# Ordering in the expert-weighting step of the PEER phase, and its interplay with the routing pipeline

A Trainium2 kernel in raw Bass, reviewed for correctness before it was run.

## The reference

~~~python
import math
import jax, jax.numpy as jnp
from jax import lax
import numpy as np
D_MODEL = 1024
BATCH = 1
SEQ = 1024
DEPTH = 1
DEC_BATCH = 8
DEC_SEQ = 16
PAST_LEN = 256
CHUNK = 64
Q_BLOCK = 128
RET_HEADS = 8
RET_HD = 64
FOX_HEADS = 8
FOX_HD = 64
D_RET = RET_HEADS * RET_HD
D_FOX = FOX_HEADS * FOX_HD
D_MIX = D_RET + D_FOX
IN_COLS = 4 * D_RET + 3 * D_FOX + FOX_HEADS
SPLITS = [D_RET, 2 * D_RET, 3 * D_RET, 4 * D_RET, 4 * D_RET + D_FOX, 4 * D_RET + 2 * D_FOX, 4 * D_RET + 3 * D_FOX]
ROPE_BASE = 10000.0
N_KEYS = 128
N_EXPERTS = N_KEYS * N_KEYS
PEER_HEADS = 8
PEER_DKEY = 256
PEER_HALF = PEER_DKEY // 2
PEER_TOPK = 16
PEER_BLOCK = 128
EPS = 1e-6
kernel_name = 'retention_fox_peer_streaming_step'
F32 = jnp.float32
def rms_norm(x, g):
    xf = x.astype(F32)
    y = xf * lax.rsqrt(jnp.mean(xf * xf, axis=-1, keepdims=True) + EPS)
    return (y * g.astype(F32)).astype(x.dtype)
def rotary(x, pos):
    half = x.shape[-1] // 2
    inv = ROPE_BASE ** (-jnp.arange(half, dtype=F32) / half)
    ang = pos.astype(F32)[:, None] * inv[None, :]
    cos = jnp.cos(ang)[None, :, None, :]
    sin = jnp.sin(ang)[None, :, None, :]
    x1 = x[..., :half].astype(F32)
    x2 = x[..., half:].astype(F32)
    return jnp.concatenate([x1 * cos - x2 * sin, x1 * sin + x2 * cos], axis=-1)
def project(h, w_in, b_f, fox_qn_g, fox_kn_g, pos):
    b, t, _ = h.shape
    z = jnp.einsum('btd,dc->btc', h, w_in)
    rq, rk, rv, rg, fq, fk, fv, ff = jnp.split(z, SPLITS, axis=-1)
    rq = rotary(rq.reshape(b, t, RET_HEADS, RET_HD), pos)
    rk = rotary(rk.reshape(b, t, RET_HEADS, RET_HD), pos) * (RET_HD ** -0.5)
    rv = rv.reshape(b, t, RET_HEADS, RET_HD).astype(F32)
    fq = rms_norm(fq.reshape(b, t, FOX_HEADS, FOX_HD), fox_qn_g)
    fk = rms_norm(fk.reshape(b, t, FOX_HEADS, FOX_HD), fox_kn_g)
    fv = fv.reshape(b, t, FOX_HEADS, FOX_HD)
    logf = jax.nn.log_sigmoid(ff.astype(F32) + b_f.astype(F32))
    return rq, rk, rv, rg, fq, fk, fv, logf
def retention(q, k, v, s0):
    b, t, h, _ = q.shape
    blen = min(CHUNK, t)
    n = t // blen
    lg = jnp.log1p(-(2.0 ** (-5.0 - jnp.arange(h, dtype=F32))))
    idx = jnp.arange(blen, dtype=F32)
    dist = idx[:, None] - idx[None, :]
    intra = jnp.where(dist[None] >= 0, jnp.exp(lg[:, None, None] * jnp.maximum(dist, 0.0)[None]), 0.0)
    q_dec = jnp.exp(lg[None, :] * (idx[:, None] + 1.0))
    k_dec = jnp.exp(lg[None, :] * (blen - 1.0 - idx[:, None]))
    s_dec = jnp.exp(lg * blen)
    def to_chunks(a):
        return a.reshape(b, n, blen, h, a.shape[-1]).transpose(1, 0, 2, 3, 4)
    def step(s, inp):
        qc, kc, vc = inp
        sc = jnp.einsum('blhd,bmhd->bhlm', qc, kc) * intra[None]
        o = (jnp.einsum('bhlm,bmhe->blhe', sc, vc)
             + jnp.einsum('blhd,bhde->blhe', qc, s) * q_dec[None, :, :, None])
        s = s * s_dec[None, :, None, None] + jnp.einsum('blhd,blhe->bhde', kc * k_dec[None, :, :, None], vc)
        return s, o
    s, o = lax.scan(step, s0, (to_chunks(q), to_chunks(k), to_chunks(v)))
    o = o.transpose(1, 0, 2, 3, 4).reshape(b, t, h, -1)
    return o, s
def fox_block(q, k, v, cq, ck, qpos, kpos):
    logits = jnp.einsum('bqhd,bkhd->bhqk', q, k).astype(F32) * (FOX_HD ** -0.5)
    logits = logits + (cq.transpose(0, 2, 1)[..., :, None] - ck.transpose(0, 2, 1)[..., None, :])
    mask = kpos[None, :] <= qpos[:, None]
    logits = jnp.where(mask[None, None], logits, -jnp.inf)
    p = jax.nn.softmax(logits, axis=-1)
    return jnp.einsum('bhqk,bkhd->bqhd', p.astype(v.dtype), v)
def fox_prompt(q, k, v, logf):
    b, t, h, d = q.shape
    c = jnp.cumsum(logf, axis=1)
    pos = jnp.arange(t)
    nb = t // Q_BLOCK
    qb = q.reshape(b, nb, Q_BLOCK, h, d).transpose(1, 0, 2, 3, 4)
    cqb = c.reshape(b, nb, Q_BLOCK, h).transpose(1, 0, 2, 3)
    pb = pos.reshape(nb, Q_BLOCK)
    out = lax.map(lambda a: fox_block(a[0], k, v, a[1], c, a[2], pos), (qb, cqb, pb))
    return out.transpose(1, 0, 2, 3, 4).reshape(b, t, h, d)
def fox_sample(q, k, v, logf, ck, cv, clogf):
    p = ck.shape[1]
    t = q.shape[1]
    k_all = jnp.concatenate([ck.astype(k.dtype), k], axis=1)
    v_all = jnp.concatenate([cv.astype(v.dtype), v], axis=1)
    c = jnp.cumsum(jnp.concatenate([clogf.astype(F32), logf], axis=1), axis=1)
    kpos = jnp.arange(p + t)
    qpos = p + jnp.arange(t)
    return fox_block(q, k_all, v_all, c[:, p:], c, qpos, kpos)
def combine(ro, rg, fo, ret_out_g, fox_out_g, w_out, dtype):
    b, t = rg.shape[:2]
    r = rms_norm(ro, ret_out_g).reshape(b, t, D_RET) * jax.nn.silu(rg.astype(F32))
    f = rms_norm(fo, fox_out_g).reshape(b, t, D_FOX)
    m = jnp.concatenate([r.astype(dtype), f.astype(dtype)], axis=-1)
    return jnp.einsum('btc,cd->btd', m, w_out)
def peer_tokens(x, wq, keys, u, v):
    n = x.shape[0]
    q = jnp.einsum('nd,dc->nc', x, wq).reshape(n, PEER_HEADS, 2, PEER_HALF)
    s1 = jnp.einsum('nhd,hkd->nhk', q[:, :, 0], keys[0]).astype(F32)
    s2 = jnp.einsum('nhd,hkd->nhk', q[:, :, 1], keys[1]).astype(F32)
    v1, i1 = lax.top_k(s1, PEER_TOPK)
    v2, i2 = lax.top_k(s2, PEER_TOPK)
    cand = (v1[..., :, None] + v2[..., None, :]).reshape(n, PEER_HEADS, PEER_TOPK * PEER_TOPK)
    cv, ci = lax.top_k(cand, PEER_TOPK)
    e = (jnp.take_along_axis(i1, ci // PEER_TOPK, axis=-1) * N_KEYS
         + jnp.take_along_axis(i2, ci % PEER_TOPK, axis=-1))
    g = jax.nn.softmax(cv, axis=-1)
    ue = u[e]
    ve = v[e]
    act = jax.nn.gelu(jnp.einsum('nd,nhkd->nhk', x, ue).astype(F32))
    w = (g * act).astype(x.dtype)
    return jnp.einsum('nhk,nhkd->nd', w, ve)
def peer(x, wq, keys, u, v):
    b, t, d = x.shape
    flat = x.reshape(-1, d)
    n = flat.shape[0]
    if n % PEER_BLOCK == 0 and n > PEER_BLOCK:
        blocks = flat.reshape(n // PEER_BLOCK, PEER_BLOCK, d)
        out = lax.map(lambda xb: peer_tokens(xb, wq, keys, u, v), blocks)
    else:
        out = peer_tokens(flat, wq, keys, u, v)
    return out.reshape(b, t, d)
def layer(x, pos, s0, past, norm1_g, w_in, b_f, fox_qn_g, fox_kn_g, ret_out_g, fox_out_g,
          w_out, norm2_g, peer_wq, peer_keys, peer_u, peer_v):
    h = rms_norm(x, norm1_g)
    rq, rk, rv, rg, fq, fk, fv, logf = project(h, w_in, b_f, fox_qn_g, fox_kn_g, pos)
    ro, s_new = retention(rq, rk, rv, s0)
    if past is None:
        fo = fox_prompt(fq, fk, fv, logf)
    else:
        fo = fox_sample(fq, fk, fv, logf, past[0], past[1], past[2])
    x = x + combine(ro, rg, fo, ret_out_g, fox_out_g, w_out, x.dtype)
    x = x + peer(rms_norm(x, norm2_g), peer_wq, peer_keys, peer_u, peer_v)
    return x, fk, fv, logf, s_new.astype(x.dtype)
def setup_inputs(seed: int = 0) -> dict:
    key = jax.random.key(seed)
    ks = jax.random.split(key, 20)
    nrm = jax.random.normal
    return {
        'x_prompt': nrm(ks[0], (BATCH, SEQ, D_MODEL), F32),
        'x_sample': nrm(ks[1], (DEC_BATCH, DEC_SEQ, D_MODEL), F32),
        'cache_fox_k': nrm(ks[2], (DEPTH, DEC_BATCH, PAST_LEN, FOX_HEADS, FOX_HD), F32),
        'cache_fox_v': nrm(ks[3], (DEPTH, DEC_BATCH, PAST_LEN, FOX_HEADS, FOX_HD), F32),
        'cache_fox_logf': jax.nn.log_sigmoid(2.0 + nrm(ks[4], (DEPTH, DEC_BATCH, PAST_LEN, FOX_HEADS), F32)),
        'state_ret': 0.5 * nrm(ks[5], (DEPTH, DEC_BATCH, RET_HEADS, RET_HD, RET_HD), F32),
        'norm1_g': 1.0 + 0.02 * nrm(ks[6], (DEPTH, D_MODEL), F32),
        'w_in': nrm(ks[7], (DEPTH, D_MODEL, IN_COLS), F32) * (D_MODEL ** -0.5),
        'b_f': 2.0 + 0.5 * nrm(ks[8], (DEPTH, FOX_HEADS), F32),
        'fox_qn_g': 1.0 + 0.02 * nrm(ks[9], (DEPTH, FOX_HEADS, FOX_HD), F32),
        'fox_kn_g': 1.0 + 0.02 * nrm(ks[10], (DEPTH, FOX_HEADS, FOX_HD), F32),
        'ret_out_g': 1.0 + 0.02 * nrm(ks[11], (DEPTH, RET_HEADS, RET_HD), F32),
        'fox_out_g': 1.0 + 0.02 * nrm(ks[12], (DEPTH, FOX_HEADS, FOX_HD), F32),
        'w_out': nrm(ks[13], (DEPTH, D_MIX, D_MODEL), F32) * (D_MIX ** -0.5),
        'norm2_g': 1.0 + 0.02 * nrm(ks[14], (DEPTH, D_MODEL), F32),
        'peer_wq': nrm(ks[15], (DEPTH, D_MODEL, PEER_HEADS * PEER_DKEY), F32) * (D_MODEL ** -0.5),
        'peer_keys': nrm(ks[16], (DEPTH, 2, PEER_HEADS, N_KEYS, PEER_HALF), F32) * (PEER_HALF ** -0.5),
        'peer_u': nrm(ks[17], (DEPTH, N_EXPERTS, D_MODEL), F32) * (D_MODEL ** -0.5),
        'peer_v': nrm(ks[18], (DEPTH, N_EXPERTS, D_MODEL), F32) * (PEER_HEADS ** -0.5),
    }
def reference(x_prompt, x_sample, cache_fox_k, cache_fox_v, cache_fox_logf, state_ret,
              norm1_g, w_in, b_f, fox_qn_g, fox_kn_g, ret_out_g, fox_out_g, w_out, norm2_g,
              peer_wq, peer_keys, peer_u, peer_v):
    y_p = x_prompt
    y_s = x_sample
    pos_p = jnp.arange(x_prompt.shape[1])
    pos_s = PAST_LEN + jnp.arange(x_sample.shape[1])
    kp_l, vp_l, lp_l, sp_l = [], [], [], []
    ks_l, vs_l, ls_l, ss_l = [], [], [], []
    for l in range(DEPTH):
        w = (norm1_g[l], w_in[l], b_f[l], fox_qn_g[l], fox_kn_g[l], ret_out_g[l], fox_out_g[l],
             w_out[l], norm2_g[l], peer_wq[l], peer_keys[l], peer_u[l], peer_v[l])
        s0_p = jnp.zeros((x_prompt.shape[0], RET_HEADS, RET_HD, RET_HD), F32)
        y_p, kp, vp, lp, sp = layer(y_p, pos_p, s0_p, None, *w)
        past = (cache_fox_k[l], cache_fox_v[l], cache_fox_logf[l])
        y_s, kk, vv, ll, ss = layer(y_s, pos_s, state_ret[l].astype(F32), past, *w)
        kp_l.append(kp); vp_l.append(vp); lp_l.append(lp); sp_l.append(sp)
        ks_l.append(kk); vs_l.append(vv); ls_l.append(ll); ss_l.append(ss)
    new_fox_k_p = jnp.stack(kp_l)
    new_fox_v_p = jnp.stack(vp_l)
    new_fox_logf_p = jnp.stack(lp_l)
    new_state_ret_p = jnp.stack(sp_l)
    new_fox_k_s = jnp.stack(ks_l)
    new_fox_v_s = jnp.stack(vs_l)
    new_fox_logf_s = jnp.stack(ls_l)
    new_state_ret_s = jnp.stack(ss_l)
    return (y_p, y_s, new_fox_k_p, new_fox_v_p, new_fox_logf_p, new_state_ret_p,
            new_fox_k_s, new_fox_v_s, new_fox_logf_s, new_state_ret_s)
_drawn_inputs = setup_inputs
def setup_inputs(seed=0):
    import zlib
    import numpy as np
    out = dict(_drawn_inputs(seed))
    spreads = {}
    factors = {'fox_qn_g': 3.387,
     'fox_kn_g': 2.723,
     'ret_out_g': 12.222,
     'fox_out_g': 7.645,
     'norm2_g': 7.889}
    for name, (base, spread) in spreads.items():
        noise = np.random.default_rng([zlib.crc32(name.encode()), seed]).standard_normal(out[name].shape)
        drawn = base * np.exp(spread * noise) if base else spread * noise
        out[name] = __import__('jax').numpy.asarray(drawn.astype(out[name].dtype))
    for name, factor in factors.items():
        out[name] = (out[name] * factor).astype(out[name].dtype)
    return out
~~~

## The kernel before

This version failed with a data race:

~~~text
RaceCondition: Single-core race (core 0)
READ(gel) without proper synchronization with prior op WRITE(gel) which is DVE instruction #833, but this READ is only synchronized with DVE instructions through #832.
Prior Instruction I-14740 : DVE TensorScalarPtr wait:S[g_moved_6]>=16 out=[dt.float32@gel_set+12:[[32, 128], [1, 4]]] in=[dt.float32@dots_set:[[256, 128], [1, 4]], 0.5, dt.float32@Xreg_set+256:[[4384, 128], [1, 4]]] op0=AluOpType.mult reverse0=False op1=AluOpType.mult reverse1=False apply_transpose=False is_tensor_scalar_addr=False is_scalar_tensor_tensor=True is_tensor_tensor_scan=False negate_second_output=False 
Current Instruction I-14742 : DVE TensorScalarPtr wait:S[gel2_6]>=1 out=[dt.float32@gel_set:[[32, 128], [1, 4]]] in=[dt.float32@gel_set+8:[[32, 128], [1, 4]], 1, dt.float32@gel_set+12:[[32, 128], [1, 4]]] op0=AluOpType.add reverse0=False op1=AluOpType.mult reverse1=False apply_transpose=False is_tensor_scalar_addr=False is_scalar_tensor_tensor=True is_tensor_tensor_scan=False negate_second_output=False  update:S[elink_6]++1
~~~

Parts that the change does not touch are left out, as marked.

~~~python
import math
import numpy as np
import concourse.bass as bass
from concourse import mybir
from contextlib import ExitStack
F32 = mybir.dt.float32
BF16 = mybir.dt.bfloat16
U32 = mybir.dt.uint32
I32 = mybir.dt.int32
ALU = mybir.AluOpType
ACT = mybir.ActivationFunctionType
AX = mybir.AxisListType
P = 128
D = 1024
KC = D // P
NP_TOK, NB, NS, PAST = 1024, 8, 16, 256
TILES = (NP_TOK + NB * NS) // P
PT = NP_TOK // P
ST = PT
NH, HD = 8, 64
GW = NH * HD
PAIRS = NH // 2
EPS = 1e-6
BIG = 1e30
TOPK, NKEY, PH = 16, 128, 8
GELU_C = 2.0 * math.sqrt(2.0 / math.pi)
def emit(nc, a):
    ctx = ExitStack()
    with ctx:
        def sb(name, shape, dt=F32):
            return ctx.enter_context(nc.sbuf_tensor(name, shape, dt))
# ... lines 32 to 69 left out
        held = ctx.enter_context(nc.semaphore("held"))
# ... lines 71 to 78 left out
        def program(body):
            phases.append(body)
            with ExitStack() as ph:
                def sem(name):
                    used.append(nc.alloc_semaphore(f"{name}_{len(phases)}"))
                    return used[-1]
                def ps(name, shape):
                    return ph.enter_context(nc.psum_tensor(f"{name}_{len(phases)}", shape, F32))
# ... lines 87 to 180 left out
        RQ, RK, RV, RG, FQ, FK, FV = range(7)
        def projection(groups):
            def body(block, sem, ps):
# ... lines 184 to 367 left out
                def _(dve):
                    count = [0]
                    def link(ins):
                        count[0] += 1
                        ins.then_inc(link_sem, 1)
# ... lines 373 to 382 left out
                    for n, (g, t) in enumerate(steps):
                        zn = z[n % 3][:, :]
                        kind = 0 if t < PT else 1
                        if g in (RQ, RK):
# ... lines 387 to 389 left out
                            A = tmp[:, 2, :].rearrange("p (h a d) -> p h a d", h=NH, a=2)
                            B = tmp[:, 3, :].rearrange("p (h a d) -> p h a d", h=NH, a=2)
# ... lines 392 to 400 left out
                            dve.sem_inc(z_free[n % 3], 1)
                            link(nc.vector.tensor_tensor(tmp[:, 4, :], tmp[:, 2, :], tmp[:, 3, :], ALU.add))
                            if g == RQ:
                                if m >= 2:
# ... lines 405 to 412 left out
                        if g in (RG, FQ, FK):
# ... lines 414 to 418 left out
                            if g == RG:
                                dve.wait_ge(gate_exp, m + 1)
                                link(nc.vector.tensor_scalar_add(tmp[:, 4, :], tmp[:, 2 + m % 2, :], 1.0))
                                link(nc.vector.reciprocal(tmp[:, 5, :], tmp[:, 4, :]))
                                link(nc.vector.tensor_tensor(tmp[:, 4, :], zn, tmp[:, 5, :], ALU.mult))
                                dve.sem_inc(z_free[n % 3], 1)
                                link(nc.vector.tensor_tensor(tmp[:, 5, :], tmp[:, 4, :], gain_ret, ALU.mult))
                                link(nc.vector.tensor_tensor(tmp[:, 4, :], tmp[:, 5, :], mixo[:, t, 0:GW], ALU.mult))
                                dve.wait_ge(rs_done, m + 1)
                                link(nc.vector.tensor_tensor(heads(mixo[:, t, 0:GW]), heads(tmp[:, 4, :]),
                                                             bc(small[:, 32 + o:40 + o].unsqueeze(2), [P, NH, HD]),
                                                             ALU.mult))
                            else:
                                mt = order[n]
                                dve.wait_ge(rs_done, m + 1)
                                link(nc.vector.tensor_tensor(heads(tmp[:, 4, :]), heads(zn),
                                                             bc(small[:, 32 + o:40 + o].unsqueeze(2), [P, NH, HD]),
                                                             ALU.mult))
# ... lines 437 to 446 left out
        def phase_retention(block, sem, ps):
# ... lines 448 to 544 left out
            def _(dve):
                count = [0]
                def link(ins):
                    count[0] += 1
                    ins.then_inc(link_sem, 1)
# ... lines 550 to 558 left out
                for t in range(PT):
# ... lines 560 to 564 left out
                    else:
                        link(nc.vector.tensor_tensor(stt, up, st, ALU.add))
                        nc.vector.tensor_tensor(st, stt, sd, ALU.mult).then_inc(st_done, 1)
                    dve.wait_ge(st_done, t + 1)
# ... lines 569 to 578 left out
                for r in range(PAIRS):
# ... lines 580 to 582 left out
                    dve.wait_ge(sn_done, 2 * r + 2)
                    link(nc.vector.tensor_tensor(sadd[:, r], snew[r % 2], s0[:, r], ALU.add))
                    nc.vector.tensor_scalar(sadd[:, r], sadd[:, r], sdec[:, 1, r:r + 1], None,
                                            ALU.mult).then_inc(sn_out, 1)
# ... lines 587 to 599 left out
        def phase_fox(block, sem, ps):
# ... lines 601 to 637 left out
            NSTEP = NH * PT
# ... lines 639 to 659 left out
            def _(pe):
# ... lines 661 to 731 left out
                def sample_scores(b):
# ... lines 733 to 740 left out
                    S = S2[b % 2]
# ... lines 742 to 920 left out
        NSEG = 2 * PH
        wq = Rreg[:, 0:KC * 2048].rearrange("p (k c) -> p k c", k=KC)
        keysT = Rreg[:, 16384:18432].rearrange("p (s n) -> p s n", s=NSEG)
        def phase_peer(block, sem, ps):
            NR = 8
# ... lines 926 to 934 left out
            idxH = Xreg[:, 0:2 * P].bitcast(I32).rearrange("p (a k j) -> p a k j", a=2, j=4)
            gateH = Xreg[:, 2 * P:4 * P].rearrange("p (a k j) -> p a k j", a=2, j=4)
            X0 = 4 * P
            vals = Xreg[:, X0:X0 + 256].rearrange("p (s n) -> p s n", s=NSEG)
# ... lines 939 to 962 left out
            QUERY_STEPS = [[("q", 0), ("q", 1), ("t", 0)], [("q", 2), ("t", 1), ("q", 3), ("t", 2), ("t", 3)]]
# ... lines 964 to 983 left out
            R = {n: sem("r_" + n) for n in names}
# ... lines 985 to 1062 left out
                for t in range(TILES):
                    pool.wait_ge(moved, 16 * (t + 1))
                    for s in range(P):
                        gather(t, s)
            @block.scalar
            def _(act):
                def evacuate_x(t):
                    act.wait_ge(R["xt_mm"], t + 1)
                    nc.scalar.copy(xT[:, 0:4, :], tp[:, 0:4, :])
                    nc.scalar.copy(xT[:, 4:8, :], tp[:, 4:8, :]).then_inc(R["xt_ev"], 1)
                def copy_q(t, b):
                    act.wait_ge(R["q_mm"], 4 * t + b + 1)
                    nc.scalar.copy(qsb[:, b % 2, :], qflat[b % 2]).then_inc(R["q_cp"], 1)
                def evacuate_q(t, b):
                    act.wait_ge(R["qt_mm"], 4 * t + b + 1)
                    nc.scalar.copy(qTs[:, 4 * b:4 * b + 4, :], spp[b % 2][:, :, :]).then_inc(R["q_ev"], 1)
                def move_q(t, part):
                    for f, b in QUERY_STEPS[part]:
                        (copy_q if f == "q" else evacuate_q)(t, b)
                def evacuate_s(t, b):
                    act.wait_ge(R["s_mm"], 4 * t + b + 1)
                    nc.scalar.copy(sc[:, 4 * b:4 * b + 4, :], spp[b][:, :, :]).then_inc(R["s_ev"], 1)
                def gate_exp(t):
                    act.wait_ge(R["csub"], t + 1)
                    nc.scalar.activation(ef, ef, ACT.Exp).then_inc(R["gexp"], 1)
                def move_blocks(t, done, src, dst, sem_moved):
                    act.wait_ge(done, t + 1)
                    for b in range(4):
                        for j in range(4):
                            nc.scalar.copy(dst[32 * b:32 * b + 32, t % 2, :, j],
                                           src[32 * j:32 * j + 32, 32 * b:32 * b + 32]).then_inc(sem_moved, 1)
                def gelu_tanh(t, k):
                    n = 32 * t + k
                    act.wait_ge(gel1, n + 1)
                    nc.scalar.activation(gel[:, n % 2, 2, :], gel[:, n % 2, 1, :], ACT.Tanh).then_inc(gel2, 1)
                def square(t):
                    act.wait_ge(x1_done, t + 1)
                    if t >= 1:
                        act.wait_ge(xrs, t)
                    nc.scalar.activation(xn[t], xt[t % 2], ACT.Square, accum_out=small[:, 56:57]).then_inc(xsq, 1)
                for t in range(TILES + 2):
                    if 1 <= t <= TILES:
                        act.wait_ge(t_mm, t)
                        nc.scalar.copy(mT[t - 1][:, 0:4, :], tp[:, 0:4, :]).then_inc(ev_a, 1)
                    if t == ROUTE0 + 1:
                        evacuate_x(0)
                    if t == ROUTE0 + 3:
                        move_q(0, 0)
                        move_q(0, 1)
                        for b in range(4):
                            evacuate_s(0, b)
                    if t == TILES + 1:
                        gate_exp(0)
                    if t >= 2:
                        square(t - 2)
                    for m in (2 * t, 2 * t + 1):
                        if m < TILES:
                            if m >= 1:
                                act.wait_ge(ss_done, m)
                            nc.scalar.activation(sq, mixo[:, m, GW:], ACT.Square).then_inc(sq_done, 1)
                move_blocks(0, sel_done, idxf, idxH, moved)
                move_blocks(0, gate_done, gate, gateH, g_moved)
                for t in range(TILES):
                    for k in range(32):
                        if t < TILES - 1:
                            if k == 1:
                                evacuate_x(t + 1)
                            elif k == 5:
                                move_q(t + 1, 0)
                            elif k == 9:
                                move_q(t + 1, 1)
                            elif k == 13:
                                for b in range(4):
                                    evacuate_s(t + 1, b)
                            elif k == 31:
                                gate_exp(t + 1)
                        gelu_tanh(t, k)
                    if t < TILES - 1:
                        move_blocks(t + 1, sel_done, idxf, idxH, moved)
                        move_blocks(t + 1, gate_done, gate, gateH, g_moved)
            @block.tensor
            def _(pe):
                def turn_x(t, src):
                    for k in range(KC):
                        last = nc.tensor.transpose(tp[:, k, :], src[:, k * P:(k + 1) * P], ident[:, :])
                    last.then_inc(R["xt_mm"], 1)
                def query(t, b):
                    if b == 0:
                        pe.wait_ge(R["xt_ev"], t + 1)
                    if b >= 2:
                        pe.wait_ge(R["q_cp"], 4 * t + b - 1)
                    elif t >= 1:
                        pe.wait_ge(R["s_ev"], 4 * t)
                    for k in range(KC):
                        last = nc.tensor.matmul(qflat[b % 2], xT[:, k, :], wq[:, k, 512 * b:512 * b + 512],
                                                start=(k == 0), stop=(k == KC - 1))
                    last.then_inc(R["q_mm"], 1)
                def turn_q(t, b):
                    pe.wait_ge(R["q_cp"], 4 * t + b + 1)
                    if b >= 2:
                        pe.wait_ge(R["q_ev"], 4 * t + b - 1)
                    for i in range(4):
                        last = nc.tensor.transpose(spp[b % 2][:, i, :], qsb[:, b % 2, i * P:(i + 1) * P], ident[:, :])
                    last.then_inc(R["qt_mm"], 1)
                def queries(t, part):
                    for f, b in QUERY_STEPS[part]:
                        (query if f == "q" else turn_q)(t, b)
                def key_scores(t):
                    pe.wait_ge(R["q_ev"], 4 * t + 4)
                    for b in range(4):
                        for i in range(4):
                            s = 4 * b + i
                            last = nc.tensor.matmul(spp[b][:, i, :], qTs[:, s, :], keysT[:, s, :],
                                                    start=True, stop=True)
                        last.then_inc(R["s_mm"], 1)
                def add_v(t, k):
                    n = 32 * t + k
                    if k == 0 and t >= 1:
                        pe.wait_ge(y_out, t)
                    pe.wait_ge(strip_done, n + 1)
                    for c in range(2):
                        for j in range(4):
                            last = nc.tensor.matmul(yp[32 * j:32 * j + 32, 512 * c:512 * c + 512],
                                                    strips[:, n % 2, j, :],
                                                    ring[(4 * n + j) % NR][:, D + 512 * c:D + 512 * c + 512],
                                                    start=(k == 0), stop=(k == 31))
                    last.then_inc(uv_free, 1)
                def turn_mix(t):
                    pe.wait_ge(mix_done, t + 1)
                    if t >= 1:
                        pe.wait_ge(ev_a, t)
                        pe.wait_ge(ev_v, t)
                    for k in range(KC):
                        last = nc.tensor.transpose(tp[:, k, :], mixo[:, t, k * P:(k + 1) * P], ident[:, :])
                    last.then_inc(t_mm, 1)
                turn_mix(0)
                for t in range(TILES):
                    pe.wait_ge(ev_a, t + 1)
                    pe.wait_ge(ev_v, t + 1)
                    if t == ROUTE0:
                        pe.wait_ge(xn_done, 1)
                        turn_x(0, xn[0])
                        pe.wait_ge(R["xt_ev"], 1)
                    if t + 1 < TILES:
                        turn_mix(t + 1)
                    if t == ROUTE0 + 1:
                        pe.wait_ge(wq_in, 16 * (KC + 1))
                        pe.wait_ge(x1_done, t - 1)
                        queries(0, 0)
                        queries(0, 1)
                        key_scores(0)
                        pe.wait_ge(R["s_ev"], 4)
                    if t >= 2:
                        pe.wait_ge(x1_done, t - 1)
                    for c in range(2):
                        for k in range(KC):
                            if t == 0 and c == 0:
                                pe.wait_ge(w_in[k], 16)
                            last = nc.tensor.matmul(oy[t % 2][c], mT[t][:, k, :], wout[:, k, 512 * c:512 * c + 512],
                                                    start=(k == 0), stop=(k == KC - 1))
                    last.then_inc(y_mm, 1)
                pe.wait_ge(x1_done, TILES)
                for t in range(TILES):
                    for k in range(32):
                        if t < TILES - 1:
                            if k == 1:
                                pe.wait_ge(R["xn_in"], 16 * t + 16)
                                turn_x(t + 1, xns)
                            elif k == 5:
                                queries(t + 1, 0)
                            elif k == 9:
                                queries(t + 1, 1)
                            elif k == 13:
                                key_scores(t + 1)
                        add_v(t, k)
            @block.vector
            def _(dve):
                def dot(t, s):
                    n = t * P + s
                    dve.wait_ge(uv_in[n % NR], 16 * (n // NR) + 16)
                    row = ring[n % NR][:, 0:D]
                    nc.vector.scalar_tensor_tensor(out=row, in0=row, scalar=1.0, in1=xrep[:, s % 4, :],
                                                   op0=ALU.mult, op1=ALU.mult,
                                                   accum_out=dots[:, t % 2, s:s + 1]).then_inc(dot_done, 1)
                links = [0]
                def link(ins):
                    links[0] += 1
                    ins.then_inc(elink, 1)
                    dve.wait_ge(elink, links[0])
                def weigh(t, k):
                    n = 32 * t + k
                    x = dots[:, t % 2, 4 * k:4 * k + 4]
                    g = gel[:, n % 2]
                    dve.wait_ge(dot_done, 4 * n + 4)
                    link(nc.vector.scalar_tensor_tensor(out=g[:, 0, :], in0=x, scalar=0.5 * GELU_C * 0.044715, in1=x,
                                                        op0=ALU.mult, op1=ALU.mult))
                    nc.vector.scalar_tensor_tensor(out=g[:, 1, :], in0=g[:, 0, :], scalar=0.5 * GELU_C, in1=x,
                                                   op0=ALU.add, op1=ALU.mult).then_inc(gel1, 1)
                    if k == 0:
                        dve.wait_ge(g_moved, 16 * (t + 1))
                    nc.vector.scalar_tensor_tensor(out=g[:, 3, :], in0=x, scalar=0.5, in1=gateH[:, t % 2, k, :],
                                                   op0=ALU.mult, op1=ALU.mult)
                    dve.wait_ge(gel2, n + 1)
                    link(nc.vector.scalar_tensor_tensor(out=g[:, 0, :], in0=g[:, 2, :], scalar=1.0, in1=g[:, 3, :],
                                                        op0=ALU.add, op1=ALU.mult))
                    if n >= 2:
                        dve.wait_ge(uv_free, n - 1)
                    nc.vector.tensor_tensor(strips[:, n % 2], bc(e32[:, :].unsqueeze(1), [P, 4, 32]),
                                            bc(g[:, 0, :].unsqueeze(2), [P, 4, 32]), ALU.mult).then_inc(strip_done, 1)
                def finish(t):
                    dve.wait_ge(uv_free, 32 * (t + 1))
                    dve.wait_ge(xb_in, 16 * t + 16)
                    nc.vector.tensor_tensor(xb, yp[:, :], xb, ALU.add).then_inc(y_out, 1)
                rcount = [0]
                def rlink(ins):
                    rcount[0] += 1
                    ins.then_inc(R["rlink"], 1)
                    dve.wait_ge(R["rlink"], rcount[0])
                def route(t):
                    cand2 = sc2.rearrange("p (h a) n -> p h (a n)", a=2)
                    dve.wait_ge(R["s_ev"], 4 * t + 4)
                    for s in range(NSEG):
                        last = nc.vector.max(vals[:, s, 0:8], sc[:, s, :])
                        if s % 4 == 3 and s < NSEG - 1:
                            yield
                    rlink(last)
                    yield
                    for s in range(NSEG):
                        nc.vector.max_index(idx[:, s, 0:8], vals[:, s, 0:8], sc[:, s, :])
                        last = nc.vector.match_replace(sc2[:, s, :], vals[:, s, 0:8], sc[:, s, :], -3e38)
                        if s % 2 == 1 and s < NSEG - 1:
                            yield
                    rlink(last)
                    yield
                    for s in range(NSEG):
                        last = nc.vector.max(vals[:, s, 8:16], sc2[:, s, :])
                        if s % 4 == 3 and s < NSEG - 1:
                            yield
                    rlink(last)
                    yield
                    for s in range(NSEG):
                        last = nc.vector.max_index(idx[:, s, 8:16], vals[:, s, 8:16], sc2[:, s, :])
                        if s % 4 == 3 and s < NSEG - 1:
                            yield
                    rlink(last)
                    yield
                    v4 = vals.rearrange("p (h a) n -> p h a n", a=2)
                    nc.vector.tensor_copy(fidx, idx)
                    rlink(nc.vector.tensor_tensor(cand.rearrange("p h (i j) -> p h i j", i=TOPK),
                                                  bc(v4[:, :, 0, :].unsqueeze(3), [P, PH, TOPK, TOPK]),
                                                  bc(v4[:, :, 1, :].unsqueeze(2), [P, PH, TOPK, TOPK]),
                                                  ALU.add))
                    yield
                    for h in range(PH):
                        last = nc.vector.max(cval[:, h, 0:8], cand[:, h, :])
                        if h in (2, 5):
                            yield
                    rlink(last)
                    yield
                    for h in range(PH):
                        nc.vector.max_index(ci[:, h, 0:8], cval[:, h, 0:8], cand[:, h, :])
                        last = nc.vector.match_replace(cand2[:, h, :], cval[:, h, 0:8], cand[:, h, :], -3e38)
                        if h < PH - 1:
                            yield
                    rlink(last)
                    yield
                    for h in range(PH):
                        last = nc.vector.max(cval[:, h, 8:16], cand2[:, h, :])
                        if h in (2, 5):
                            yield
                    rlink(last)
                    yield
                    for h in range(PH):
                        last = nc.vector.max_index(ci[:, h, 8:16], cval[:, h, 8:16], cand2[:, h, :])
                        if h in (2, 5):
                            yield
                    rlink(last)
                    yield
                    cflat = ci.rearrange("p h n -> p (h n)")
                    if t >= 1:
                        dve.wait_ge(moved, 16 * t)
                    rlink(nc.vector.tensor_scalar(cia, cflat, 4, None, ALU.logical_shift_right))
                    rlink(nc.vector.tensor_copy(cif[:, 0, :], cia))
                    yield
                    rlink(nc.vector.tensor_scalar(cia, cflat, 15, None, ALU.bitwise_and))
                    rlink(nc.vector.tensor_copy(cif[:, 1, :], cia))
                    yield
                    f4 = fidx.rearrange("p (h a) n -> p h a n", a=2)
                    oh = sc.rearrange("p s n -> p (s n)").rearrange("p (k j) -> p k j", j=TOPK)
                    oh4 = oh.rearrange("p (h k) j -> p h k j", h=PH)
                    for half in range(2):
                        rlink(nc.vector.tensor_tensor(oh, bc(cif[:, half, :].unsqueeze(2), [P, P, TOPK]),
                                                      bc(iota[:, :].unsqueeze(1), [P, P, TOPK]), ALU.is_equal))
                        yield
                        rlink(nc.vector.tensor_tensor(oh4, oh4, bc(f4[:, :, half, :].unsqueeze(2),
                                                                   [P, PH, TOPK, TOPK]), ALU.mult))
                        yield
                        rlink(nc.vector.tensor_reduce(sel[:, half, :], oh, AX.X, ALU.add))
                        yield
                    nc.vector.scalar_tensor_tensor(out=idxf, in0=sel[:, 0, :], scalar=float(NKEY),
                                                   in1=sel[:, 1, :], op0=ALU.mult, op1=ALU.add).then_inc(sel_done, 1)
                    nc.vector.tensor_tensor(ef, cval, bc(cval[:, :, 0:1], [P, PH, TOPK]), ALU.subtract
                                            ).then_inc(R["csub"], 1)
                    yield
                    dve.wait_ge(R["gexp"], t + 1)
                    rlink(nc.vector.tensor_reduce(ssum[:, 0:8], ef, AX.X, ALU.add))
                    rlink(nc.vector.reciprocal(small[:, 48:56], ssum[:, 0:8]))
                    if t >= 1:
                        dve.wait_ge(g_moved, 16 * t)
                    nc.vector.tensor_tensor(gate[:, :].rearrange("p (h n) -> p h n", h=PH), ef,
                                            bc(small[:, 48:56].unsqueeze(2), [P, PH, TOPK]),
                                            ALU.mult).then_inc(gate_done, 1)
                def heads(ap):
                    return ap.rearrange("p (h d) -> p h d", h=NH)
                def normalise(t):
                    o = 8 * (t % 2)
                    dve.wait_ge(sq_done, t + 1)
                    nc.vector.tensor_reduce(small[:, o:o + 8], heads(sq), AX.X, ALU.add).then_inc(ss_done, 1)
                    dve.wait_ge(rs_done, t + 1)
                    nc.vector.tensor_tensor(heads(mixo[:, t, GW:]), heads(mixo[:, t, GW:]),
                                            bc(small[:, 32 + o:40 + o].unsqueeze(2), [P, NH, HD]),
                                            ALU.mult).then_inc(vlink, 1)
                    dve.wait_ge(vlink, t + 1)
                    nc.vector.tensor_tensor(mixo[:, t, GW:], mixo[:, t, GW:], gain_fox[:, :],
                                            ALU.mult).then_inc(mix_done, 1)
                first = route(0)
                for t in range(TILES + 2):
                    if 1 <= t <= TILES:
                        dve.wait_ge(t_mm, t)
                        nc.vector.tensor_copy(mT[t - 1][:, 4:8, :], tp[:, 4:8, :]).then_inc(ev_v, 1)
                    if t >= 2:
                        m = t - 2
                        dve.wait_ge(y_mm, m + 1)
                        dve.wait_ge(x_in[m % 2], 16 * (m // 2 + 1))
                        for c in range(2):
                            last = nc.vector.tensor_tensor(xt[m % 2][:, 512 * c:512 * c + 512], oy[m % 2][c],
                                                           xt[m % 2][:, 512 * c:512 * c + 512], ALU.add)
                        last.then_inc(x1_done, 1)
                        dve.wait_ge(xrs, m + 1)
                        if m == 0:
                            dve.wait_ge(g2_in, 16)
                        nc.vector.scalar_tensor_tensor(out=xn[m], in0=xt[m % 2], scalar=small[:, 60:61],
                                                       in1=grow[:, :], op0=ALU.mult, op1=ALU.mult).then_inc(xn_done, 1)
                    for m in (2 * t, 2 * t + 1):
                        if m < TILES:
                            normalise(m)
                    if 5 <= t <= 9:
                        for _ in range(10):
                            next(first, None)
                dve.wait_ge(xn_done, TILES)
                dve.wait_ge(x1_out[0], 16 * 5)
                for _ in first:
                    pass
                dve.wait_ge(e32_in, 16)
                for t in range(TILES):
                    dve.wait_ge(xr_in, 64 * (t + 1))
                    coming = route(t + 1) if t + 1 < TILES else iter(())
                    for s in range(P):
                        dot(t, s)
                        if s % 4 == 3:
                            weigh(t, s // 4)
                        if s == 4 and t >= 1:
                            finish(t - 1)
                        if s >= 68:
                            next(coming, None)
                    for _ in coming:
                        pass
                finish(TILES - 1)
        program(phase_norm)
        program(projection([RQ, RK, RV]))
        program(phase_retention)
        program(projection([RG, FQ, FK, FV]))
        recycle()
        program(phase_fox)
        program(phase_peer)
def shape_constants():
    f = np.float32
    n = np.arange(P)
    pos = np.empty((P, TILES), np.float64)
    for t in range(PT):
        pos[:, t] = t * P + n
    pos[:, ST] = PAST + n % NS
    inv = (10000.0 ** (-np.arange(32, dtype=f) / 32)).astype(f)
    ang = (pos.astype(f)[:, :, None] * inv[None, None, :]).astype(f).astype(np.float64)
    lg = np.log1p(-(2.0 ** (-5.0 - np.arange(NH))))
    step = np.stack([n + 1.0, n % NS + 1.0])
    grown = lg[None, None, :] * step[:, :, None]
    dec = np.stack([np.exp(grown), np.exp(-grown) * HD ** -0.5])
    span = np.array([P, NS])
    sdec = np.empty((P, 2, PAIRS))
    for par in range(2):
        for r in range(PAIRS):
            sdec[64 * par:64 * par + 64, :, r] = np.exp(lg[2 * r + par] * span)[None, :]
    same = (n[:, None] // NS) == (n[None, :] // NS)
    later = n[:, None] <= n[None, :]
    causal = np.stack([later, later & same], axis=1)
    maskq = np.where(n[None, :] > n[:, None], BIG, 0.0)
    maskn = np.where(np.arange(NS)[None, :] > (n % NS)[:, None], BIG, 0.0)
    e8 = np.zeros((NH, NH, P))
    e8[np.arange(NH), np.arange(NH), :] = 1.0
    e64 = np.zeros((NB * NH, NB, P))
    for b in range(NB):
# ... lines 1465 to 1477 left out
_DIRECT = ["x_prompt", "x_sample", "cache_fox_k", "cache_fox_v", "state_ret", "norm1_g", "w_in", "b_f", "fox_qn_g",
           "fox_kn_g", "ret_out_g", "fox_out_g", "w_out", "norm2_g", "peer_wq"]
_OUTS = [("y_prompt", (1, NP_TOK, D)), ("y_sample", (NB, NS, D)),
# ... lines 1481 to 1484 left out
def kernel(**inputs):
# ... lines 1486 to 1498 left out
    for name, v in data.items():
        arrays[f"in_{name}"] = v
        a[name] = nc.dram_tensor(f"in_{name}", v.shape, mybir.dt.from_np(v.dtype), kind="ExternalInput").ap()
    for name, shape in _OUTS:
        a[name] = nc.dram_tensor(f"out_{name}", shape, F32, kind="ExternalOutput").ap()
    a["xn"] = nc.dram_tensor("xn_scratch", (TILES, P, D), F32, kind="Internal").ap()
    a["x1"] = nc.dram_tensor("x1_scratch", (TILES, P, D), F32, kind="Internal").ap()
# ... lines 1506 to 1509 left out
~~~

## The change

The change orders the product of dot and gate before the step that combines it with the tanh result. It sends that product through the `link` helper, so the Vector engine waits for its own write before reading `g[:, 3, :]`. The rest of the phase is unchanged: gathers feed dots, ScalarE supplies the tanh, the TensorEngine accumulates the value rows, and routing for the next tile is interleaved with the current one.

~~~diff
--- before.py
+++ after.py
@@ -1259,10 +1259,10 @@
                     nc.vector.scalar_tensor_tensor(out=g[:, 1, :], in0=g[:, 0, :], scalar=0.5 * GELU_C, in1=x,
                                                    op0=ALU.add, op1=ALU.mult).then_inc(gel1, 1)
                     if k == 0:
                         dve.wait_ge(g_moved, 16 * (t + 1))
-                    nc.vector.scalar_tensor_tensor(out=g[:, 3, :], in0=x, scalar=0.5, in1=gateH[:, t % 2, k, :],
-                                                   op0=ALU.mult, op1=ALU.mult)
+                    link(nc.vector.scalar_tensor_tensor(out=g[:, 3, :], in0=x, scalar=0.5, in1=gateH[:, t % 2, k, :],
+                                                        op0=ALU.mult, op1=ALU.mult))
                     dve.wait_ge(gel2, n + 1)
                     link(nc.vector.scalar_tensor_tensor(out=g[:, 0, :], in0=g[:, 2, :], scalar=1.0, in1=g[:, 3, :],
                                                         op0=ALU.add, op1=ALU.mult))
                     if n >= 2:
~~~

## The check

The check is the build for the chip, then a run in the instruction-level simulator with its race detector on. The run must end, and the outputs must be finite and agree with the reference within bounds. The ways it can end:

A. it passes
B. a data race: two accesses to the same memory (SBUF, PSUM or DRAM) that nothing orders, a PSUM bank conflict among them
C. a semaphore race: a wait that different increments can meet, or an increment or clear that is not ordered with a wait and can change what the wait sees
D. deadlock or hang: instructions wait on each other for ever, whether the build finds the cycle, the simulator stops, or the run times out
E. NaN or inf turns up in an output or on the way
F. wrong values: finite, but they differ from the reference by more than the check allows
G. a read of memory that was never written or still holds another tile's data, or an access out of bounds
H. the build refuses the kernel: no space, an operand or instruction that the hardware rules do not allow, or a check of the builder such as low-precision accumulation
I. the chip stops the program with an error

## The review, before the run

**The reported race.** `g[:, 3, :]` is now written inside `link(...)`, which increments `elink` and waits for the running count. Only the Vector engine increments `elink`, and `links[0]` grows in program order, so the extra link keeps the count consistent. The combine reads `g[:, 2, :]` after `gel2 >= n + 1` and `g[:, 3, :]` after the link. This race is closed.

**The rest of `weigh`.**
- `g[:, 0, :]` is linked before each read. A later link covers all earlier Vector instructions, so reuse at n+2 is ordered.
- `g[:, 1, :]` is rewritten only after `gel2` for n-2 was awaited. ScalarE overwrites `g[:, 2, :]` only after `gel1` for the new n.
- `strips[:, n % 2]` waits for `uv_free >= n - 1`, which is completion of `add_v` for n-2.
- `gateH` holds two tiles. ScalarE refills a half after a `gate_done` that follows its last readers.
- `dots` are covered by `dot_done >= 4 * n + 4`.

**PSUM and the TensorEngine.** The four `yp` groups write different quadrants. Each starts at `k == 0` and adds through `k == 31`. By the Trainium skill's PSUM page, the start flag clears one bank over the written quadrants, so these groups do not disturb each other. Reuse of `tp`, `spp` and `qflat` is guarded by `xt_ev`, `q_cp`, `q_ev` and `s_ev`.

**Routing for the next tile: least trusted.** The old run stopped at n = 0, so the interleaved loop has never run to its end. The Vector engine calls `next(coming, None)` once per `s >= 68`, so call i falls at s = 67 + i.

Yields in `route`, by stage:

| Stage | Yields | Total |
|---|---|---|
| first max | 4 | 4 |
| index/replace | 8 | 12 |
| second max | 4 | 16 |
| second index | 4 | 20 |
| candidates | 1 | 21 |
| candidate max | 3 | 24 |
| candidate index/replace | 8 | 32 |
| second candidate max | 3 | 35 |
| second candidate index | 3 | 38 |
| `cia`/`cif` | 2 | 40 |
| two one-hot halves | 6 | 46 |
| after `csub` | 1 | 47 |

`csub` is therefore issued in call 47, at s = 114. Call 48, at s = 115, emits `dve.wait_ge(R["gexp"], t + 1)`. For tile 0 the generator is `route(1)`, so this waits for `gexp >= 2`. `gate_exp(0)` supplied only one increment.

The second increment comes from `gate_exp(1)`, which ScalarE reaches at `elif k == 31`, after `gelu_tanh(0, 30)`. Before that, `gelu_tanh(0, 29)` needs `gel1 >= 30`, which `weigh(0, 29)` at s = 119 supplies. The Vector engine has issued only `weigh(0, 28)` when it blocks at s = 115. ScalarE waits on `gel1` and the Vector engine waits on `gexp`, so neither can move.

The wait would be safe only after `weigh(t, 30)`, at s = 123 or later, which means call 56 or later. A small miscount does not rescue it.

The prologue supports the count. `first` gets 50 calls during t = 5..9. ScalarE's `gate_exp(0)` comes before `square(8)`, which the Vector engine's t = 10 step needs, so `csub` must fall within those 50 calls. The old run got past that point. In the main loop that puts the `gexp` wait at s = 118 at the latest, still before s = 123.

**Other stops before that point.** `s_ev` for tile 1 comes at k = 13, well before s = 68. `moved >= 16` is already met. The ring slots appear to be recycled through `uv_free`, though the body of `gather` is not shown. No earlier race appears in tile 0. The arithmetic is sound but cannot be reached to the end.

Chances: A 4%, B 3%, C 1%, D 89%, E 0.5%, F 1%, G 0.5%, H 0.5%, I 0.5%.

Forecast: D

## The result

The version deadlocked.

~~~text
DeadlockException: Deadlock detected!
simulate(): machine quiescent with 54 timeline(s) still parked — deadlock:
  core 0 I-11501: parked on DeviceAcquire { device: Engine { engine: PE, component: WAIT_STAGE }, role: OTHER, parts: DeviceParts { mask: 65535, mode: 0 } }
  core 0 I-11501: parked on SemWait { wait: SyncWait { sync_type: semaphore, id: 178, ant_name: Some("strip_done_6"), wait_mode: sem_ge_imm, wait_value: Some(30), wait_reg: None }, receive_overhead_ns: 29 }
  core 0 I-11502: parked on DeviceAcquire { device: Engine { engine: PE, component: WAIT_STAGE }, role: OTHER, parts: DeviceParts { mask: 65535, mode: 0 } }
  core 0 I-11503: parked on DeviceAcquire { device: Engine { engine: PE, component: WAIT_STAGE }, role: OTHER, parts: DeviceParts { mask: 65535, mode: 0 } }
  core 0 I-11504: parked on DeviceAcquire { device: Engine { engine: PE, component: WAIT_STAGE }, role: OTHER, parts: DeviceParts { mask: 65535, mode: 0 } }
  core 0 I-11505: parked on DeviceAcquire { device: Engine { engine: PE, component: WAIT_STAGE }, role: OTHER, parts: DeviceParts { mask: 65535, mode: 0 } }
  core 0 I-11506: parked on DeviceAcquire { device: Engine { engine: PE, component: WAIT_STAGE }, role: OTHER, parts: DeviceParts { mask: 65535, mode: 0 } }
  core 0 I-11507: parked on DeviceAcquire { device: Engine { engine: PE, component: WAIT_STAGE }, role: OTHER, parts: DeviceParts { mask: 65535, mode: 0 } }
  core 0 I-11508: parked on DeviceAcquire { device: Engine { engine: PE, component: WAIT_STAGE }, role: OTHER, parts: DeviceParts { mask: 65535, mode: 0 } }
  core 0 I-11510: parked on DeviceAcquire { device: Engine { engine: PE, component: ISSUE_QUEUE }, role: OTHER, parts: DeviceParts { mask: 65535, mode: 0 } }
  core 0 I-15433: parked on SemWait { wait: SyncWait { sync_type: semaphore, id: 201, ant_name: Some("r_gexp_6"), wait_mode: sem_ge_imm, wait_value: Some(2), wait_reg: None }, receive_overhead_ns: 7 }
  core 0 I-15435: parked on DeviceAcquire { device: Engine { engine: DVE, component: WAIT_STAGE }, role: OTHER, parts: DeviceParts { mask: 65535, mode: 0 } }
  core 0 I-15437: parked on DeviceAcquire { device: Engine { engine: DVE, component: WAIT_STAGE }, role: OTHER, parts: DeviceParts { mask: 65535, mode: 0 } }
  core 0 I-5668: parked on SemWait { wait: SyncWait { sync_type: semaphore, id: 176, ant_name: Some("dot_done_6"), wait_mode: sem_ge_imm, wait_value: Some(128), wait_reg: None }, receive_overhead_ns: 0 }
[cut]
~~~

## The repair

A later version passed the same check. Against the failing version:

~~~diff
--- before.py
+++ after.py
@@ -977,18 +977,19 @@
             dot_done, uv_free, strip_done = sem("dot_done"), sem("uv_free"), sem("strip_done")
             gel1, gel2, elink = sem("gel1"), sem("gel2"), sem("elink")
             e32_in, sel_done, gate_done, moved = sem("e32_in"), sem("sel_done"), sem("gate_done"), sem("moved")
             g_moved, xr_in = sem("g_moved"), sem("xr_in")
             y_out, xb_in, out_done = sem("y_out"), sem("xb_in"), sem("out_done")
             names = ("xn_in", "xt_mm", "xt_ev", "q_mm", "q_cp", "qt_mm", "q_ev", "s_mm", "s_ev",
                      "csub", "gexp", "rlink")
             R = {n: sem("r_" + n) for n in names}
             ROUTE0 = 2
+            ROUTE_S, GATE_K = 52, 28
             uv_tab = a["peer_uv"]
             @block.sync
             def _(sp):
                 for k in range(KC):
                     sp.dma_start(wout[:, k, :], a["w_out"][0, k * P:(k + 1) * P, :]).then_inc(w_in[k], 16)
                 for t in range(2):
                     sp.dma_start(xt[t], a["x_prompt"][0, t * P:(t + 1) * P, :]).then_inc(x_in[t], 16)
                 sp.dma_start(grow[:, :], a["norm2_g"].partition_broadcast(P)
                              .rearrange("p a c -> p (a c)")).then_inc(g2_in, 16)
@@ -1121,58 +1122,65 @@
                                 act.wait_ge(ss_done, m)
                             nc.scalar.activation(sq, mixo[:, m, GW:], ACT.Square).then_inc(sq_done, 1)
                 move_blocks(0, sel_done, idxf, idxH, moved)
                 move_blocks(0, gate_done, gate, gateH, g_moved)
                 for t in range(TILES):
                     for k in range(32):
                         if t < TILES - 1:
                             if k == 1:
                                 evacuate_x(t + 1)
-                            elif k == 5:
-                                move_q(t + 1, 0)
-                            elif k == 9:
-                                move_q(t + 1, 1)
-                            elif k == 13:
+                            elif k in (4, 6, 8, 10):
+                                copy_q(t + 1, (k - 4) // 2)
+                            elif k in (5, 7, 9, 11):
+                                evacuate_q(t + 1, (k - 5) // 2)
+                            elif k == 12:
                                 for b in range(4):
                                     evacuate_s(t + 1, b)
-                            elif k == 31:
+                            elif k == GATE_K - 1:
                                 gate_exp(t + 1)
+                            elif k == GATE_K:
+                                move_blocks(t + 1, sel_done, idxf, idxH, moved)
+                            elif k == GATE_K + 1:
+                                move_blocks(t + 1, gate_done, gate, gateH, g_moved)
                         gelu_tanh(t, k)
-                    if t < TILES - 1:
-                        move_blocks(t + 1, sel_done, idxf, idxH, moved)
-                        move_blocks(t + 1, gate_done, gate, gateH, g_moved)
             @block.tensor
             def _(pe):
                 def turn_x(t, src):
                     for k in range(KC):
                         last = nc.tensor.transpose(tp[:, k, :], src[:, k * P:(k + 1) * P], ident[:, :])
                     last.then_inc(R["xt_mm"], 1)
-                def query(t, b):
-                    if b == 0:
+                def query(t, b, half):
+                    if b == 0 and half == 0:
                         pe.wait_ge(R["xt_ev"], t + 1)
-                    if b >= 2:
-                        pe.wait_ge(R["q_cp"], 4 * t + b - 1)
-                    elif t >= 1:
-                        pe.wait_ge(R["s_ev"], 4 * t)
-                    for k in range(KC):
+                    if half == 0:
+                        if b >= 2:
+                            pe.wait_ge(R["q_cp"], 4 * t + b - 1)
+                        elif t >= 1:
+                            pe.wait_ge(R["s_ev"], 4 * t)
+                    for k in range(4 * half, 4 * half + 4):
                         last = nc.tensor.matmul(qflat[b % 2], xT[:, k, :], wq[:, k, 512 * b:512 * b + 512],
                                                 start=(k == 0), stop=(k == KC - 1))
-                    last.then_inc(R["q_mm"], 1)
+                    if half:
+                        last.then_inc(R["q_mm"], 1)
                 def turn_q(t, b):
                     pe.wait_ge(R["q_cp"], 4 * t + b + 1)
                     if b >= 2:
                         pe.wait_ge(R["q_ev"], 4 * t + b - 1)
                     for i in range(4):
                         last = nc.tensor.transpose(spp[b % 2][:, i, :], qsb[:, b % 2, i * P:(i + 1) * P], ident[:, :])
                     last.then_inc(R["qt_mm"], 1)
                 def queries(t, part):
                     for f, b in QUERY_STEPS[part]:
-                        (query if f == "q" else turn_q)(t, b)
+                        if f == "q":
+                            query(t, b, 0)
+                            query(t, b, 1)
+                        else:
+                            turn_q(t, b)
                 def key_scores(t):
                     pe.wait_ge(R["q_ev"], 4 * t + 4)
                     for b in range(4):
                         for i in range(4):
                             s = 4 * b + i
                             last = nc.tensor.matmul(spp[b][:, i, :], qTs[:, s, :], keysT[:, s, :],
                                                     start=True, stop=True)
                         last.then_inc(R["s_mm"], 1)
                 def add_v(t, k):
@@ -1222,23 +1230,23 @@
                                                     start=(k == 0), stop=(k == KC - 1))
                     last.then_inc(y_mm, 1)
                 pe.wait_ge(x1_done, TILES)
                 for t in range(TILES):
                     for k in range(32):
                         if t < TILES - 1:
                             if k == 1:
                                 pe.wait_ge(R["xn_in"], 16 * t + 16)
                                 turn_x(t + 1, xns)
-                            elif k == 5:
-                                queries(t + 1, 0)
-                            elif k == 9:
-                                queries(t + 1, 1)
-                            elif k == 13:
+                            elif 3 <= k <= 10:
+                                query(t + 1, (k - 3) // 2, (k - 3) % 2)
+                            if k in (5, 7, 9, 11):
+                                turn_q(t + 1, (k - 5) // 2)
+                            if k == 12:
                                 key_scores(t + 1)
                         add_v(t, k)
             @block.vector
             def _(dve):
                 def dot(t, s):
                     n = t * P + s
                     dve.wait_ge(uv_in[n % NR], 16 * (n // NR) + 16)
                     row = ring[n % NR][:, 0:D]
                     nc.vector.scalar_tensor_tensor(out=row, in0=row, scalar=1.0, in1=xrep[:, s % 4, :],
@@ -1357,19 +1365,19 @@
                         rlink(nc.vector.tensor_tensor(oh4, oh4, bc(f4[:, :, half, :].unsqueeze(2),
                                                                    [P, PH, TOPK, TOPK]), ALU.mult))
                         yield
                         rlink(nc.vector.tensor_reduce(sel[:, half, :], oh, AX.X, ALU.add))
                         yield
                     nc.vector.scalar_tensor_tensor(out=idxf, in0=sel[:, 0, :], scalar=float(NKEY),
                                                    in1=sel[:, 1, :], op0=ALU.mult, op1=ALU.add).then_inc(sel_done, 1)
                     nc.vector.tensor_tensor(ef, cval, bc(cval[:, :, 0:1], [P, PH, TOPK]), ALU.subtract
                                             ).then_inc(R["csub"], 1)
-                    yield
+                def gates(t):
                     dve.wait_ge(R["gexp"], t + 1)
                     rlink(nc.vector.tensor_reduce(ssum[:, 0:8], ef, AX.X, ALU.add))
                     rlink(nc.vector.reciprocal(small[:, 48:56], ssum[:, 0:8]))
                     if t >= 1:
                         dve.wait_ge(g_moved, 16 * t)
                     nc.vector.tensor_tensor(gate[:, :].rearrange("p (h n) -> p h n", h=PH), ef,
                                             bc(small[:, 48:56].unsqueeze(2), [P, PH, TOPK]),
                                             ALU.mult).then_inc(gate_done, 1)
                 def heads(ap):
@@ -1407,32 +1415,35 @@
                         if m < TILES:
                             normalise(m)
                     if 5 <= t <= 9:
                         for _ in range(10):
                             next(first, None)
                 dve.wait_ge(xn_done, TILES)
                 dve.wait_ge(x1_out[0], 16 * 5)
                 for _ in first:
                     pass
+                gates(0)
                 dve.wait_ge(e32_in, 16)
                 for t in range(TILES):
                     dve.wait_ge(xr_in, 64 * (t + 1))
                     coming = route(t + 1) if t + 1 < TILES else iter(())
                     for s in range(P):
                         dot(t, s)
                         if s % 4 == 3:
                             weigh(t, s // 4)
+                        if s >= ROUTE_S and (s % 4 < 3 or s % 8 == 3):
+                            next(coming, None)
                         if s == 4 and t >= 1:
                             finish(t - 1)
-                        if s >= 68:
-                            next(coming, None)
-                    for _ in coming:
-                        pass
+                        if t + 1 < TILES and s == 4 * GATE_K + 1:
+                            for _ in coming:
+                                pass
+                            gates(t + 1)
                 finish(TILES - 1)
         program(phase_norm)
         program(projection([RQ, RK, RV]))
         program(phase_retention)
         program(projection([RG, FQ, FK, FV]))
         recycle()
         program(phase_fox)
         program(phase_peer)
 def shape_constants():
~~~

## Which parts matter

Each of these was run through the same check:

- only the part of the repair at lines 986 to 986 (from `uv_tab = a["peer_uv"]`) of the failing version: deadlocked, as before
- only the part of the repair at lines 1149 to 1169 (from `def query(t, b):`) of the failing version: deadlocked, as before
- only the part of the repair at lines 1366 to 1366 (from `yield`) of the failing version: deadlocked, as before
- the repair without its part at lines 1130 to 1142 (from `elif k == 5:`) of the failing version: deadlocked, as before
- the repair without its part at lines 1231 to 1235 (from `elif k == 5:`) of the failing version: deadlocked, as before
- the repair without its part at lines 1416 to 1429 (from `dve.wait_ge(e32_in, 16)`) of the failing version: deadlocked, as before

## Why

**The fault.** Two engines run the same tile in orders that contradict each other. In the Vector program, `route` issues `.then_inc(R["csub"], 1)`, yields, and then runs `dve.wait_ge(R["gexp"], t + 1)`. In the ScalarE program, `gate_exp(t + 1)` stands under `elif k == 31:`, behind `gelu_tanh(t, k)` for k = 0 to 30.

**Where the Vector engine stops.** `next(coming, None)` runs once for each `s >= 68`, so call i falls at s = 67 + i. `route` has 46 yields before `csub` and one after it. Call 47, at s = 114, therefore issues `csub`. Call 48, at s = 115, follows `weigh(0, 28)` in the loop body and reaches the `gexp` wait. The generator is `route(1)`, so it asks for 2. Only `gate_exp(0)` has run. This is the message's `r_gexp_6` with `wait_value: Some(2)`.

**Where the holder is.** The second increment is `gate_exp(1)`. ScalarE must first run `gelu_tanh(0, 29)`, which waits for `gel1 >= 30`. That increment comes from `weigh(0, 29)` at s = 119, behind the blocked call at s = 115. The Vector engine waits for ScalarE, and ScalarE waits for a later Vector instruction.

The TensorEngine entry agrees. `strip_done_6` at 30 is the wait of `add_v(0, 29)`, so 29 strips were finished and the next was not. ScalarE's own entry is not in the printed part of the message. The wait for `dot_done_6` at 128 can only follow: at s = 115 just 116 dots have been issued. Its issuer is in lines left out.

**The change under review.** The new `link` did not create this cycle. Its wait is met, and the cycle needs none of its lines. The earlier run stopped on the race at n = 0, before the interleaved routing began.

**What cures it.** Read as code, the cure is the new place of the exp and of its wait.
- ScalarE runs `gate_exp(t + 1)` at k = 27.
- With `ROUTE_S` = 52, seven calls fall in every eight s. Call 47, which issues `csub`, falls at s = 105, before `weigh(t, 27)` at s = 111.
- `gates(t + 1)`, now outside `route`, waits for `gexp` at s = 113, after `weigh(t, 27)`, which itself needs a tanh that follows the exp.

Both waits now have their increments ahead of them, so this is a real cure. The earlier start matters: with `s >= 68` kept, `csub` would come after s = 111, and a `gate_exp` at k = 27 would deadlock (not run).

**What the runs of parts decide.** The constants alone, the split `query` alone, and the replaced `yield` alone do not cure. The ScalarE, TensorEngine and Vector loop parts are each needed within the repair.

The last four listed runs do not isolate the `gexp` wait, because by reading each of them can also block elsewhere:
- With only the replaced `yield`, or without the Vector loop part, `gates` is never called, so `move_blocks(0, gate_done, ...)` never proceeds.
- Without the ScalarE part, `move_q` at k = 5 waits for a query whose second half the TensorEngine issues at k = 6.
- Without the TensorEngine part, `copy_q` at k = 4 waits for a query issued at k = 5.

The query split and the respread of the query copies have nothing to do with the `gexp` cycle.

**Smallest repair (not run).** In the failing version, `elif k == 31:` would become `elif k == 28:` or `elif k == 29:`. `csub` at s = 114 lies between `weigh(t, 27)` and `weigh(t, 28)`, so ScalarE can reach the exp and finish it without `weigh(t, 29)`. A value of 30 would still need `weigh(t, 29)`. Whether anything else in the failing version would then stop it is not settled.

## On a chip

It would also hang a chip: the two engines run in-order streams that wait on each other's semaphores, and no timing lets either move. This rests on the code's order and on the Trainium skill's "Debugging Trainium Hangs", which lists an unsatisfiable set of semaphore waits as a cause of kernel hangs; no chip run is shown.

## The review in hindsight

The review was right in letter, cause and place. The deciding step was counting the yields and turning calls into s: "`csub` is therefore issued in call 47, at s = 114. Call 48, at s = 115". It then placed the ScalarE increment in its own program, "after `gelu_tanh(0, 30)`", and found that this needs a `weigh` the Vector engine had not yet issued. The tool's values, `gexp` at 2 and `strip_done` at 30, match that position exactly.

Two further steps made it firm. It stated how far off the wait was, "call 56 or later", so a small miscount could not change the answer. It also checked the count independently against the prologue, which had already run. It closed the repaired race first and then asked which code that earlier stop had kept from running. No real flaw shows.

## What to carry to other kernels

When a fix removes the first failure, treat the code behind that point as never run and trace it in full. Where a generator interleaves one pipeline with another, count its yields and place every semaphore wait at a concrete trip. Then place the matching increment in the other engine's program and check that nothing ahead of it needs a later trip of the waiter. When such a handoff is moved in one engine's loop, check it again against the order of the others: the repair without any one of its ScalarE, TensorEngine or Vector loop parts deadlocked.
